# A change to a kernel

A Trainium2 kernel in raw Bass. Each change is traced through the code before it is run; then its result is given, and at the end why.

## The inputs

From the reference program:

~~~python
D_MODEL = 1024
BATCH = 1
SEQ = 1024
DEPTH = 1
DEC_BATCH = 8
DEC_SEQ = 4
PAST_LEN = 4096
PAGE_SIZE = 128
HEAD_DIM = 64
N_ATTN_HEADS = 8
N_MLSTM_HEADS = 4
N_HGRN_HEADS = 4
ATTN_WIDTH = N_ATTN_HEADS * HEAD_DIM
MLSTM_WIDTH = N_MLSTM_HEADS * HEAD_DIM
HGRN_WIDTH = N_HGRN_HEADS * HEAD_DIM
MIX_WIDTH = ATTN_WIDTH + MLSTM_WIDTH + HGRN_WIDTH
PROJ_SPLITS = (ATTN_WIDTH, ATTN_WIDTH, ATTN_WIDTH,
               MLSTM_WIDTH, MLSTM_WIDTH, MLSTM_WIDTH, MLSTM_WIDTH, N_MLSTM_HEADS, N_MLSTM_HEADS,
               HGRN_WIDTH, HGRN_WIDTH, HGRN_WIDTH, HGRN_WIDTH)
PROJ_WIDTH = 3 * ATTN_WIDTH + 4 * MLSTM_WIDTH + 2 * N_MLSTM_HEADS + 4 * HGRN_WIDTH
DILATED_PATTERNS = ((128, 1), (512, 4), (2048, 16))
MAX_WINDOW = 2048
QBLOCK = 128
N_REL_BUCKETS = 32
REL_MAX_DISTANCE = 2048
CONV_WIDTH = 4
MLSTM_CHUNK = 64
HGRN_CHUNK = 64
D_FF = 4 * D_MODEL
EPS = 1e-6
NEG_BIG = -1e30
kernel_name = 'hymba_dilated_mlstm_hgrn2_step'
~~~

The reference program's inputs, by name, type and shape:

~~~text
x_prompt: float32 [1, 1024, 1024]
x_sample: float32 [8, 4, 1024]
cache_attn_k: float32 [1, 8, 2048, 8, 64]
cache_attn_v: float32 [1, 8, 2048, 8, 64]
state_mlstm_conv: float32 [1, 8, 3, 512]
state_mlstm_C: float32 [1, 8, 4, 64, 64]
state_mlstm_n: float32 [1, 8, 4, 64]
state_mlstm_m: float32 [1, 8, 4]
state_hgrn_S: float32 [1, 8, 4, 64, 64]
rel_bias: float32 [32, 8]
g_mix: float32 [1, 1024]
w_in: float32 [1, 1024, 3592]
mlstm_gate_b: float32 [1, 2, 4]
mlstm_conv_w: float32 [1, 4, 512]
mlstm_norm_g: float32 [1, 256]
hgrn_lb_raw: float32 [1, 256]
hgrn_norm_g: float32 [1, 256]
w_out: float32 [1, 1024, 1024]
g_ffn: float32 [1, 1024]
w_up: float32 [1, 1024, 4096]
w_down: float32 [1, 4096, 1024]
g_final: float32 [1024]
~~~

## The kernel

This version passes the check below. Parts that the changes do not touch are left out, as marked.

~~~python
from contextlib import ExitStack
import numpy as np
import concourse.bass as bass
from concourse import mybir
ALU = mybir.AluOpType
ACT = mybir.ActivationFunctionType
AX = mybir.AxisListType
F32 = mybir.dt.float32
F32R = mybir.dt.float32r
F16 = mybir.dt.float16
P = 128
D = 1024
KD = D // P
S = 1024
NB, NT = 8, 4
NS = NB * NT
NTOK = S + NS
TG = NTOK // 3
H, E = 8, 64
HM = 4
NCH = S // P
NTILE = NCH + 1
# ... lines 23 to 27 left out
NLEV = 8
UW = 256
TOE = S + P - 1
NKEY = 4 * NFAR + 4 * P + NS
# ... lines 32 to 35 left out
def rows(i):
    return P if i < NCH else NS
def tile_tokens(i):
    return slice(i * P, i * P + rows(i))
def _bucket(dist):
    n = np.asarray(dist).astype(np.int32)
    scaled = np.log(np.maximum(n, 1) / 16) / np.log(2048 / 16)
# ... lines 43 to 101 left out
def program(nc, i_, o_):
    ctx = ExitStack()
    with ctx:
        def sb(name, shape):
            return ctx.enter_context(nc.sbuf_tensor(name, shape, F32))
        def sem(name):
            return ctx.enter_context(nc.semaphore(name))
        PS = ctx.enter_context(nc.psum_tensor("PS", [P, 8, 512], F32))
# ... lines 110 to 161 left out
        XH, XL = (place(n, at, 8448, F32R) for n, at in (("x_high", 30720), ("x_low", 39168)))
# ... lines 163 to 186 left out
        atts = view(R_atts, 0, a=4, s=NS)
# ... lines 188 to 193 left out
        mo = view(R_mo, 0, i=NTILE, n=256)
        hi = view(R_hi, 0, i=NTILE, n=256)
        hg = view(R_hg, 0, i=NTILE, n=256)
        ident = sb("ident", [P, P])
        gmix = sb("gmix", [P, KD])
        gffn = sb("gffn", [P, KD])
        gout = sb("gout", [P, KD])
# ... lines 201 to 205 left out
        stat = sb("stat", [P, 4, 12])
# ... lines 207 to 224 left out
        sumsq_ready, meansq_ready, rms_ready = sem("sumsq_ready"), sem("meansq_ready"), sem("rms_ready")
        xs_ready, xs_transposed = sem("xs_ready"), sem("xs_transposed")
        f_taken, f_high, f_split = sem("half_taken"), sem("half_high"), sem("half_split")
        chunk_high, chunk_split = sem("chunk_high"), sem("chunk_split")
# ... lines 229 to 244 left out
        def half(j, kk):
            return slice(4 * kk, 4 * kk + 4), tile_tokens(j)
        def last_tokens(i):
            return slice(i * P, (i + 1) * P) if i < NCH else slice(NTOK - P, NTOK)
        def product(pe, out, lhs, rhs, n):
            for k in range(n):
                (lh, ll), (rh, rl_) = lhs(k), rhs(k)
                pe.matmul(out, ll, rh, start=(k == 0), stop=False)
                pe.matmul(out, lh, rl_, start=False, stop=False)
                mm = pe.matmul(out, lh, rh, start=False, stop=(k == n - 1))
            return mm
        def product_by_columns(pe, out, terms):
            for n, (lhs, rhs) in enumerate(terms):
                w = rhs.shape[1] // 4
                for j in range(4):
                    mm = pe.matmul(out[32 * j:32 * j + 32], lhs, rhs[:, w * j:w * j + w],
                                   start=(n == 0), stop=(n == len(terms) - 1))
            return mm
# ... lines 263 to 418 left out
        W_CHUNKS = ([("g", None)] + [("t", c + n * P) for c in (MQ, MK, HQ, HF) for n in range(2)] +
# ... lines 420 to 422 left out
        NW = len(W_CHUNKS)
# ... lines 424 to 832 left out
        hrstd = sb("hrstd", [P, 2, NTILE, HM])
# ... lines 834 to 878 left out
        def d1_pe(pe, t):
# ... lines 880 to 901 left out
            def sums():
# ... lines 903 to 912 left out
                for h in (0, 2, 1, 3):
# ... lines 914 to 917 left out
                    else:
                        for b in range(NB):
                            mm = pe.matmul(o, masked_q(qm_flat[h // 2])[0][pt, b, :], Css[pt, b, h // 2, :],
# ... lines 921 to 923 left out
                for h in range(HM):
                    mm = pe.matmul(PS[0:r, 6, h * (E + 1):(h + 1) * (E + 1)], Wm[0:r, h, 0:r], vm[0:r, c, h, :],
                                   start=True, stop=True)
                if c < NCH:
                    for a in range(2):
                        mm = pe.matmul(PS[:, 7, a * 130:(a + 1) * 130],
# ... lines 930 to 932 left out
            def sample_update(a):
# ... lines 934 to 936 left out
                for b in range(NB):
                    mm = pe.matmul(PS[:, 2 + b // 2, (b % 2) * 130:(b % 2 + 1) * 130],
# ... lines 939 to 955 left out
        def d1_dve(dve, t):
            def col(c, g, n):
                return gcol[0:rows(c), c, g, :].unsqueeze(2).to_broadcast([rows(c), HM, n])
            def weights(c):
# ... lines 960 to 971 left out
                if c == NCH:
                    dve.wait_ge(m_kd, c + 1)
                    for h in range(HM):
                        ins = dve.tensor_tensor(kdm[0:NS, :, h, :], kd[0:NS, h, :].unsqueeze(1).to_broadcast([NS, NB, E]),
# ... lines 976 to 981 left out
            def outputs(c):
                r = rows(c)
                dve.wait_ge(g2, c + 1)
                if c < NCH:
                    for a, h2, pt in halves():
                        ins = dve.scalar_tensor_tensor(Cst[pt, a, :], Cst[pt, a, :], glc[pt, a, c:c + 1],
# ... lines 988 to 1035 left out
        X = [view(r, 0, l=NX, a=2, t=P) for r in R_x]
# ... lines 1037 to 1058 left out
        def d2_gps(pool, u):
# ... lines 1060 to 1097 left out
            if u == 4 * NCH - 3:
                pool.wait_ge(h_prod, NTILE)
                pool.wait_ge(h_zero, 1)
                for a in range(2):
                    ins = pool.tensor_copy(masked_q(hqm_flat[a])[1],
# ... lines 1103 to 1134 left out
        def d2_dve(dve, u):
# ... lines 1136 to 1148 left out
            def state(c):
                dve.wait_ge(ho_psum, c + 1)
                for a, h2, pt in halves():
                    ins = dve.scalar_tensor_tensor(Sst[pt, a, :], Sst[pt, a, :], eb[pt, a, c % 3:c % 3 + 1],
# ... lines 1153 to 1167 left out
            if u == 34:
                dve.wait_ge(kl_taken, NTILE)
                dve.wait_ge(ho_psum, NCH)
                dve.tensor_tensor(klm[0:NS], kl[0:NS, :].unsqueeze(1).to_broadcast([NS, NB, 256]),
                                  bmask2.unsqueeze(2).to_broadcast([NS, NB, 256]), ALU.mult).then_inc(h_masked, 1)
            if u >= 7 and u % 4 == 3:
                c = u // 4 - 1
                dve.wait_ge(ho_copied, c + 1)
                dve.tensor_reduce(hstat[0:rows(c), 1, c, :], osq[0:rows(c)], AX.X, ALU.add).then_inc(ho_taken, 1)
            if u == 38:
                for a in range(2):
                    dve.wait_ge(hu_psum, a + 1)
                    for h2 in range(2):
# ... lines 1181 to 1184 left out
                        dve.tensor_tensor(Sss[pt, :, a, :].rearrange("p (x y) e -> p x y e", y=4),
                                          tmpS[pt].rearrange("p (x y) e -> p x y e", y=4), upd, ALU.add).then_inc(h_upd, 1)
        def d2_pe(pe, u):
# ... lines 1188 to 1213 left out
            def apply(j):
# ... lines 1215 to 1230 left out
                if c < NCH:
                    mm = pe.matmul(o, X[c % 3][pt, NLEV - 1, a, 0:r], Sst[pt, a, :], start=False, stop=True)
                else:
                    pe.wait_ge(h_zero, 2)
                    for b in range(NB):
                        mm = pe.matmul(o, masked_q(hqm_flat[a])[0][pt, b, :], Sss[pt, b, a, :], start=False, stop=(b == NB - 1))
                mm.then_inc(inter_done, 1)
            def state(c):
                if c < NCH:
# ... lines 1240 to 1242 left out
                    for a in range(2):
                        mm = pe.matmul(PS[:, 7, 256 + a * P:256 + (a + 1) * P], kl[:, a * P:(a + 1) * P],
                                       hi[:, c, a * P:(a + 1) * P], start=True, stop=True)
                    mm.then_inc(ho_psum, 1)
                else:
                    pe.wait_ge(h_masked, 1)
                    for a in range(2):
                        for b in range(NB):
                            mm = pe.matmul(PS[:, 2 + 2 * a + b // 4, (b % 4) * P:(b % 4 + 1) * P], klm[0:NS, b, a * P:(a + 1) * P],
                                           hi[0:NS, c, a * P:(a + 1) * P], start=True, stop=True)
                        mm.then_inc(hu_psum, 1)
# ... lines 1254 to 1265 left out
        PT = [view(R_pt, n * S, k=NCH, q=P) for n in range(2)]
# ... lines 1267 to 1319 left out
        def phase_c_pe(pe):
            def scores(p):
# ... lines 1322 to 1325 left out
                for c in range(0, nk, 512):
                    for h2 in range(2):
                        part = slice(64 * h2, 64 * h2 + 64)
                        mm = pe.matmul(PS[:, 2 * h2 + c // 512, 0:min(512, nk - c)],
                                       aqk[part, hp, i * P:(i + 1) * P], aqk[part, 4 + hp, c:min(c + 512, nk)],
                                       start=True, stop=True)
                        if c + 512 >= nk:
                            mm.then_inc(s_psum, 1)
# ... lines 1334 to 1339 left out
            for n in range(2):
                mm = pe.matmul(PS[:, 4 + n, 0:NKEY // 2], rexp, keyrows[:, n * (NKEY // 2):(n + 1) * (NKEY // 2)],
                               start=True, stop=True)
            mm.then_inc(bkey_psum, 1)
            pe.wait_ge(bkey_ready, 2)
            for p in range(NP):
# ... lines 1346 to 1363 left out
                for k in range(i + 1):
                    for h2 in range(2):
                        mm = pe.matmul(PS[64 * h2:64 * h2 + 64, 6 + p % 2, 0:P], va[:, k, 2 * hp + h2, 0:E], PT[h2][:, k, :],
                                       start=(k == 0), stop=(k == i))
                mm.then_inc(o_psum, 1)
# ... lines 1369 to 1385 left out
        def phase_c_act(act):
# ... lines 1387 to 1395 left out
            for p in range(NP):
# ... lines 1397 to 1401 left out
                act.activation(mixa[:, hp, i * P:(i + 1) * P], PS[:, 6 + p % 2, 0:P], ACT.Copy).then_inc(o_taken, 1)
# ... lines 1403 to 1409 left out
        def phase_c_dve(dve):
            def biases(p):
# ... lines 1412 to 1419 left out
                for h2 in range(2):
# ... lines 1421 to 1423 left out
                    dve.tensor_tensor_reduce(PB[n % 6][:, 0:nk], scores, (GS[h2][:, 256 - nk:] if hp and i < 2 else G[h2][:, S - nk:]), -1.0, 3e38,
                                             ALU.add, ALU.min, negm[:, n % 6:n % 6 + 1]).then_inc(biased, 1)
# ... lines 1426 to 1434 left out
            for t in range(NT):
                pt = slice(32 * t, 32 * t + 32)
                ins = dve.tensor_copy(rexp[pt, :].rearrange("p (b h t) -> p b h t", b=4, h=H)[:, :, :, t],
                                      ra[pt, :].unsqueeze(1).to_broadcast([32, 4, H]))
            ins.then_inc(rexp_ready, 1)
# ... lines 1440 to 1444 left out
            for n in range(2):
                dve.tensor_tensor(R_bkey[n], PS[:, 4 + n, 0:NKEY // 2], keymask[:, n * (NKEY // 2):(n + 1) * (NKEY // 2)],
                                  ALU.add).then_inc(bkey_ready, 1)
# ... lines 1448 to 1455 left out
            for hp in range(4):
                for h2 in range(2):
                    pt = slice(64 * h2, 64 * h2 + 64)
                    ins = dve.tensor_copy(qblk[pt, hp, :, 2 * hp + h2, :], sample(aqk[pt, hp, :]))
# ... lines 1460 to 1510 left out
        def phase_e_pe(pe):
            for J in range(NJ + 1):
                if J < NJ:
                    g, k = J // NKT, J % NKT
                    for b in range(4):
# ... lines 1516 to 1519 left out
                        for a in range(4):
                            t = pe.transpose(PS[:, b, a * P:(a + 1) * P], cache[4 * g + b][:, k, a * P:(a + 1) * P],
                                             ident[:, :])
                        t.then_inc(kt_psum, 1)
                if J >= 1:
# ... lines 1525 to 1528 left out
                    for a in range(4):
                        for b in range(4):
                            mm = pe.matmul(PS[32 * b:32 * b + 32, bank, at_:at_ + P],
                                           qblk[:, a, 4 * g + b, :, :].rearrange("p h t -> p (h t)"),
                                           ktile[(J - 1) % 2][b][:, a, :], start=(a == 0), stop=(a == 3))
                    if k == NKT - 1:
                        for a in range(4):
                            mm = pe.matmul(PS[:, 5 + 2 * g, 3 * P:3 * P + NS],
                                           qblk[:, a, 4 * g:4 * g + 4, :, :].rearrange("p b h t -> p (b h t)"),
                                           knew[:, a, :], start=(a == 0), stop=(a == 3))
                    mm.then_inc(st_psum, 1)
            for g in range(2):
                pe.wait_ge(p_ready, g + 1)
                pe.wait_ge(st_taken, g + 1)
                for k in range(NKT + 1):
                    if k < NKT:
                        t = pe.transpose(PS[:, 4 + 2 * g + k // 4, (k % 4) * P:(k % 4 + 1) * P], pb[g][:, k * P:(k + 1) * P], ident[:, :])
                    else:
                        t = pe.transpose(PS[0:NS, 5 + 2 * g, 3 * P:4 * P], pb[g][:, k * P:NKEY], ident[:, :])
                t.then_inc(pk_psum, 1)
            for g in range(2):
# ... lines 1550 to 1553 left out
                for k in range(NKT + 1):
                    for b in range(4):
# ... lines 1556 to 1558 left out
                        else:
                            mm = pe.matmul(PS[32 * b:32 * b + 32, g, :], ptk[g][0:NS, k, 32 * b:32 * b + 32], vnew[0:NS, :],
                                           start=False, stop=True)
                mm.then_inc(ov_psum, 1)
                pe.wait_ge(ov_taken, g + 1)
                kt_copied(pe, NJ - 1, 2 + g)
                for a in range(4):
                    t = pe.transpose(PS[:, 2 + g, a * P:(a + 1) * P], eout[g][:, a * P:(a + 1) * P], ident[:, :])
# ... lines 1567 to 1572 left out
        def phase_e_act(act):
# ... lines 1574 to 1577 left out
            for J in range(NJ):
                for b in (0, 2):
                    take_kt(act, lambda o, s: act.activation(o, s, ACT.Copy), J, b)
# ... lines 1581 to 1583 left out
            for g in range(2):
                act.wait_ge(ov_psum, g + 1)
                act.activation(eout[g], PS[:, g, :], ACT.Copy).then_inc(ov_taken, 1)
        def phase_e_dve(dve):
            def scores(g):
                dve.wait_ge(st_psum, NKT * (g + 1))
                link("dve", dve, dve.tensor_copy(bkey[:, NKEY - NS:], bother[:, g, :]))
                dve.tensor_tensor_reduce(pb[g], PS[:, 4 + 2 * g:6 + 2 * g, :].rearrange("p a n -> p (a n)")[:, 0:NKEY], bkey,
                                         -1.0, 3e38, ALU.add, ALU.min, estat[:, g, 3:4]).then_inc(st_taken, 1)
# ... lines 1593 to 1603 left out
            for J in range(NJ):
                for b in (1, 3):
                    take_kt(dve, dve.tensor_copy, J, b)
                if J == 2:
                    dve.wait_ge(e_in, 112)
                    link("dve", dve, dve.tensor_tensor(bother, bother, bkey[:, NKEY - NS:].unsqueeze(1).to_broadcast([P, 2, NS]),
                                                       ALU.add))
# ... lines 1611 to 1618 left out
            for g in range(2):
                dve.wait_ge(eo_psum, g + 1)
                for h2 in range(2):
                    pt = slice(64 * h2, 64 * h2 + 64)
                    for a in range(4):
                        src = PS[pt, 2 + g, a * P:(a + 1) * P].rearrange("p (b h t) -> p b h t", b=4, t=NT)[:, :, 2 * a + h2, :]
                        dve.tensor_copy(atts[pt, a, 16 * g:16 * g + 16].rearrange("p (b t) -> p b t", t=NT), src)
        XH, XL = (view(x, 0, k=KD, t=NTOK) for x in (XH, XL))
        XHf = XH.bitcast(F32)
        x1 = view(R_x1, 0, i=NTILE, n=D)
        WOH = view(R_wo, 0, k=KD, n=D)
        def wo_low(k):
            return R_wo[:, 8192 + k * D:8192 + (k + 1) * D] if k < 4 else R_wo2[:, (k - 4) * D:(k - 3) * D]
        xr = view(R_xr, 0, k=KD, t=NS)
        tmp4, tmp4b = ([view(r, at + n * 512, k=4, t=P) for n in range(2)] for r, at in ((R_x1, NCH * D), (R_row, 0)))
        FB = 256
        NF = FB // P
# ... lines 1636 to 1640 left out
        CHUNKS = [(at(R_wo, k * D), wo_low(k), i_["w_out"][0, k * P:(k + 1) * P, :], at(R_x1, k * D))
                  for k in range(KD)]
        UP_CHUNKS, DOWN_CHUNKS = {}, {}
        for b in range(NBLK):
            UP_CHUNKS[b] = len(CHUNKS)
# ... lines 1646 to 1650 left out
            for f in range(NF):
                high = 2048 * f
                CHUNKS.append((at(R_down, high), at(R_down, high + 1024), wdn[NF * b + f],
# ... lines 1654 to 1657 left out
        def load_chunks(sp, first, last):
            for m in range(first, last):
                b, n = divmod(m - UP_CHUNKS[0], 4)
                if n < 2 and b >= 2:
                    sp.wait_ge(chunk_split, NW + m - 3)
                if n >= 2 and b >= 2:
                    sp.wait_ge(d_psum, ND * (b - 1))
                src = CHUNKS[m][2]
                dst = CHUNKS[m][3] if len(src.shape) == 2 else CHUNKS[m][3].rearrange("p (k n) -> p k n", k=src.shape[1])
                sp.dma_start(dst, src).then_inc(chunk_in[m % 8], 16)
        def chunk_high_part(act, m):
            act.wait_ge(chunk_in[m % 8], 16 * (m // 8 + 1))
            act.activation(CHUNKS[m][0], CHUNKS[m][3], ACT.Copy).then_inc(chunk_high, 1)
        def chunk_low_part(dve, m):
            dve.wait_ge(chunk_high, NW + m + 1)
            dve.tensor_tensor(CHUNKS[m][1], CHUNKS[m][3], CHUNKS[m][0].bitcast(F32), ALU.subtract).then_inc(chunk_split, 1)
        head_ms, head_rms, f_scaled, f_psum = sem("head_ms"), sem("head_rms"), sem("f_scaled"), sem("f_psum")
        PARTS = ((slice(0, P), slice(0, NCH)), (slice(0, NS), slice(NCH, NTILE)))
        def phase_f1_sync(sp):
            for i in range(NCH):
                sp.wait_ge(chunk_split, NW + i + 1)
# ... lines 1679 to 1756 stand in the diff
        token_psum = sem("token_psum")
# ... lines 1758 to 1794 stand in the diff
                    act.wait_ge(x1_ready, min(2 * i + 2, 2 * NCH + 1))
                    if i >= 2:
                        act.wait_ge(xs2_T, 2 * (i - 1))
                    n = D if i < NCH else 256
                    act.activation(xs2[i % 2][:, 0:n], x1[:, i, 0:n], ACT.Square, accum_out=stat[:, 0, i:i + 1]).then_inc(sumsq_ready, 1)
                    act.wait_ge(meansq_ready, NTILE + i + 1)
# ... lines 1801 to 1813 stand in the diff
                if i == NCH:
                    dve.wait_ge(token_psum, 1)
                dve.tensor_scalar(stat[:, 1, i:i + 1], sumsq, 1.0 / D, EPS,
                                  ALU.mult, ALU.add).then_inc(meansq_ready, 1)
                dve.wait_ge(rms_ready, NTILE + i + 1)
                link("dve", dve, dve.reciprocal(stat[:, 3, i:i + 1], stat[:, 2, i:i + 1]))
                dve.tensor_scalar(xs2[i % 2][:, 0:n], x1[:, i, 0:n], stat[:, 3, i:i + 1], None,
                                  ALU.mult).then_inc(xs2_ready, 1)
            dve.wait_ge(x1_in, 16 * NCH)
            for i in range(NTILE + 2):
# ... lines 1824 to 1843 stand in the diff
                            src, gain, dst = PS[:, kk, 0:P], gffn[:, kk::2], tmp4b[kk][:, :, P - NS:]
                        r = rows(j)
# ... lines 1846 to 1857 stand in the diff
        UHf = UH.bitcast(F32)
        u_pos = [R_upos[:, n * TG:(n + 1) * TG] for n in range(2)]
        u_sq = [R_usq[:, n * TG:(n + 1) * TG] for n in range(2)]
        grow, sqj3 = R_row, R_junk
        NU = 3 * NF
        ur, ur_ready = view(R_ur, 0, f=NF, t=NS), sem("ur_ready")
        u_psum, u_relu, u_squared, u_high, u_split = (sem("u_psum"), sem("u_relu"), sem("u_squared"), sem("u_high"),
                                                      sem("u_split"))
        d_taken = sem("d_taken")
# ... lines 1867 to 1872 stand in the diff
                             i_["g_final"][256 * j:256 * j + 256].rearrange("(o d) -> o d", o=1).to_broadcast([NS, 256])).then_inc(x1_in, 16)
            load_chunks(sp, DOWN_CHUNKS[0], len(CHUNKS))
            for i in range(NTILE):
                sp.wait_ge(y_ready, i + 1)
                if i < NCH:
                    sp.dma_start(o_["y_p"][0, i * P:(i + 1) * P, :], x1[:, i, :]).then_inc(y_stored, 16)
                else:
                    for j in range(4):
# ... lines 1881 to 1897 stand in the diff
                    pe.wait_ge(u_split, (b + 1) * NU - 3 + (ts.stop - 1) // TG + 1)
                    if i == NCH:
                        j = b * ND + 2 * i
                        pe.wait_ge(d_taken, j - 3)
                        pe.wait_ge(ur_ready, NF * (b + 1))
                        product_by_columns(pe, PS[:, 4 + j % 4, 0:256], [(ur[:, f], R_raw[2 * (b % 2) + f]) for f in range(NF)])\
                            .then_inc(d_psum, 1)
                        continue
                    for n in range(2):
                        j = b * ND + 2 * i + n
                        if j >= 4:
                            pe.wait_ge(d_taken, j - 3)
                        ns = slice(n * 512, (n + 1) * 512)
                        product(pe, PS[:, 4 + j % 4, :], lambda f: (UH[:, f, ts], UL[:, f, ts]),
                                lambda f: (down_w[:, f, 0, ns], down_w[:, f, 1, ns]), NF).then_inc(d_psum, 1)
            pe.wait_ge(sumsq_ready, 3 * NTILE)
            pe.matmul(PS[:, 0, 0:1], token_sum, stat[:, 0, NCH:NTILE], start=True, stop=True).then_inc(token_psum, 1)
        def phase_g_act(act):
            for b in range(NBLK):
# ... lines 1917 to 1924 stand in the diff
                    act.activation(u_sq[U % 2], u_pos[U % 2], ACT.Square).then_inc(u_squared, 1)
                    act.wait_ge(u_squared, U + 1)
                    act.activation(UH[:, f, g * TG:(g + 1) * TG], u_sq[U % 2], ACT.Copy).then_inc(u_high, 1)
                    if g == 2:
                        act.activation(ur[:, f], u_sq[U % 2][:, TG - NS:TG], ACT.Copy).then_inc(ur_ready, 1)
                    if u in UP_AT:
                        chunk_high_part(act, DOWN_CHUNKS[b] + UP_AT[u])
                if b + 1 < NBLK:
                    for c in range(2):
                        chunk_high_part(act, UP_CHUNKS[b + 1] + c)
            act.wait_ge(u_psum, NU * NBLK)
            for i in range(NTILE):
                act.wait_ge(d_taken, min((NBLK - 1) * ND + 2 * i + 2, NBLK * ND))
                n = D if i < NCH else 256
                act.activation(sqj3[:, 0:n], x1[:, i, 0:n], ACT.Square, accum_out=stat[:, 0, i:i + 1]).then_inc(sumsq_ready, 1)
                act.wait_ge(meansq_ready, 2 * NTILE + i + 1)
                act.activation(stat[:, 2, i:i + 1], stat[:, 1, i:i + 1], ACT.Sqrt).then_inc(rms_ready, 1)
        def phase_g_dve(dve):
            def final(i):
                dve.wait_ge(sumsq_ready, 2 * NTILE + i + 1)
                if i == NCH:
                    dve.wait_ge(token_psum, 2)
                dve.tensor_scalar(stat[:, 1, i:i + 1], stat[:, 0, i:i + 1] if i < NCH else PS[:, 0, 0:1], 1.0 / D, EPS,
                                  ALU.mult, ALU.add).then_inc(meansq_ready, 1)
                dve.wait_ge(rms_ready, 2 * NTILE + i + 1)
                link("dve", dve, dve.reciprocal(stat[:, 3, i:i + 1], stat[:, 2, i:i + 1]))
# ... lines 1951 to 1957 stand in the diff
            dve.wait_ge(x1_in, 16 * 18)
            for b in range(NBLK):
                for u in range(NU):
                    U = b * NU + u
# ... lines 1962 to 1968 stand in the diff
                        chunk_low_part(dve, DOWN_CHUNKS[b] + UP_AT[u - 1])
                piece_low(b * NU + NU - 1)
                for m in range(ND):
                    i, n = m // 2, m % 2
                    j = b * ND + m
                    dve.wait_ge(d_psum, j + 1)
                    part, w = (x1[:, i, n * 512:(n + 1) * 512], 512) if i < NCH else (x1s, 256)
                    dve.tensor_tensor(part, part, PS[:, 4 + j % 4, 0:w], ALU.add).then_inc(d_taken, 1)
                    if b + 1 < NBLK and m in DOWN_AT:
                        chunk_low_part(dve, UP_CHUNKS[b + 1] + DOWN_AT[m])
                    if b == NBLK - 1 and i and (n or i == NCH):
                        final(i - 1)
            final(NTILE - 1)
        PHASES = {
            "sync": [phase_a_sync, phase_b_sync, phase_c_sync, phase_e_sync, phase_f1_sync, phase_f2_sync, phase_g_sync],
            "gps": [phase_a_gps, phase_b_gps, None, None, phase_f1_gps, None, None],
            "act": [phase_a_act, phase_b_act, phase_c_act, phase_e_act, phase_f1_act, phase_f2_act, phase_g_act],
            "dve": [phase_a_dve, phase_b_dve, phase_c_dve, phase_e_dve, phase_f1_dve, phase_f2_dve, phase_g_dve],
            "pe": [phase_a_pe, phase_b_pe, phase_c_pe, phase_e_pe, phase_f1_pe, phase_f2_pe, phase_g_pe],
        }
        def run(eng, name):
# ... lines 1990 to 1996 stand in the diff
            run(sp, "sync")
        @block.gpsimd
        def _(pool):
            run(pool, "gps")
        @block.scalar
        def _(act):
            run(act, "act")
        @block.vector
        def _(dve):
            run(dve, "dve")
# ... lines 2007 to 2033 left out
~~~

## The check

Each version is built for the chip and then run in the instruction-level simulator with its race detector on. The run must end, and the outputs must be finite and agree with the reference within bounds. A version can fail by a data race, a semaphore race, a deadlock, NaN or inf, wrong values, a read of memory that it has not written, or a refusal by the build. The simulator fills memory that was never written with NaN and refuses most reads of bytes that still belong to an earlier tile.

## Change 1, to the kernel above

~~~diff
--- before.py
+++ after.py
@@ -1679,78 +1679,132 @@
                 sp.dma_start(x1[:, i, :], i_["x_prompt"][0, i * P:(i + 1) * P, :]).then_inc(x1_in, 16)
         def attended(j):
             return mixa[:, :, tile_tokens(j)] if j < NCH else atts
+        def after_f1(n):
+            return 2 * NTILE + n
+        def mix_order(j, kk):
+            return after_f1((2 * kk + j if j < 2 else 2 * j + kk) + 1)
         def phase_f1_act(act):
+            def mix_high(j, kk):
+                ks, ts = half(j, kk)
+                if kk:
+                    act.wait_ge(f_taken, after_f1(j + 1))
+                act.activation(XH[:, ks, ts], tmp4[j % 2] if kk else attended(j), ACT.Copy).then_inc(f_high, 1)
             for n, (pt, cs) in enumerate(PARTS):
                 act.wait_ge(head_ms, n + 1)
                 act.activation(hrstd[pt, :, cs, :], hstat[pt, :, cs, :], ACT.Sqrt).then_inc(head_rms, 1)
-            for j in range(NTILE):
-                if j < KD:
-                    chunk_high_part(act, j)
-                ks, ts = half(j, 0)
-                act.activation(XH[:, ks, ts], attended(j), ACT.Copy).then_inc(f_high, 1)
-            for j in range(NTILE):
-                ks, ts = half(j, 1)
-                act.wait_ge(f_taken, 2 * NTILE + j + 1)
-                act.activation(XH[:, ks, ts], tmp4[j % 2] if j < NCH else xr[:, 4:8], ACT.Copy).then_inc(f_high, 1)
+            for m in range(KD):
+                chunk_high_part(act, m)
+                if m < 2:
+                    mix_high(m, 0)
+                if m in (3, 5):
+                    mix_high(m // 2 - 1, 1)
+            for j in range(2, NCH):
+                for kk in range(2):
+                    mix_high(j, kk)
         def phase_f1_gps(pool):
-            for j in range(NTILE):
-                ks, ts = half(j, 0)
-                pool.wait_ge(f_high, 2 * NTILE + j + 1)
-                pool.tensor_tensor(XL[:, ks, ts], attended(j), XHf[:, ks, ts], ALU.subtract)
-            for j in range(NTILE):
-                ks, ts = half(j, 1)
-                pool.wait_ge(f_high, 3 * NTILE + j + 1)
-                pool.tensor_tensor(XL[:, ks, ts], tmp4[j % 2] if j < NCH else xr[:, 4:8], XHf[:, ks, ts], ALU.subtract)\
+            def mix_low(j, kk):
+                ks, ts = half(j, kk)
+                pool.wait_ge(f_high, mix_order(j, kk))
+                pool.tensor_tensor(XL[:, ks, ts], tmp4[j % 2] if kk else attended(j), XHf[:, ks, ts], ALU.subtract)\
                     .then_inc(f_split, 1)
+            for kk in range(2):
+                for j in range(2):
+                    mix_low(j, kk)
+            for j in range(2, NCH):
+                for kk in range(2):
+                    mix_low(j, kk)
         def phase_f1_dve(dve):
+            def scaled(i):
+                r = rows(i)
+                for w in range(2):
+                    part = (mo, hg)[w][0:r, i, :].rearrange("p (h e) -> p h e", e=E)
+                    ins = dve.tensor_tensor(part, part, hrstd[0:r, w, i, :].unsqueeze(2).to_broadcast([r, HM, E]), ALU.mult)
+                ins.then_inc(f_scaled, 1)
+            def with_gain(j):
+                dve.wait_ge(f_psum, j + 1)
+                if 2 <= j < NCH:
+                    dve.wait_ge(f_split, mix_order(j - 2, 1))
+                dst = tmp4[j % 2] if j < NCH else xr[:, 4:8]
+                dve.tensor_tensor(dst, PS[:, j % 2, :].rearrange("p (k t) -> p k t", t=P)[:, :, 0:rows(j)],
+                                  gout[:, 4:8].unsqueeze(2).to_broadcast([P, 4, rows(j)]), ALU.mult).then_inc(f_taken, 1)
             for pt, cs in PARTS:
                 dve.tensor_scalar(hstat[pt, :, cs, :], hstat[pt, :, cs, :], 1.0 / E, EPS, ALU.mult, ALU.add)\
                    .then_inc(head_ms, 1)
-            dve.tensor_copy(xr[:, 0:4], atts)
             for n, (pt, cs) in enumerate(PARTS):
                 dve.wait_ge(head_rms, n + 1)
                 link("dve", dve, dve.reciprocal(hrstd[pt, :, cs, :], hrstd[pt, :, cs, :]))
-            for i in range(NTILE + 2):
-                if i < NTILE:
-                    r = rows(i)
-                    for w in range(2):
-                        part = (mo, hg)[w][0:r, i, :].rearrange("p (h e) -> p h e", e=E)
-                        ins = dve.tensor_tensor(part, part, hrstd[0:r, w, i, :].unsqueeze(2).to_broadcast([r, HM, E]), ALU.mult)
-                    ins.then_inc(f_scaled, 1)
-                if i == 1:
-                    for m in range(KD):
-                        chunk_low_part(dve, m)
-                if i >= 2:
-                    j = i - 2
-                    dve.wait_ge(f_psum, j + 1)
-                    if j >= 2:
-                        dve.wait_ge(f_split, 2 * NTILE + j - 1)
-                    dve.tensor_tensor(tmp4[j % 2][:, :, 0:P] if j < NCH else xr[:, 4:8], PS[:, j % 2, :].rearrange("p (k t) -> p k t", t=P)[:, :, 0:rows(j)],
-                                      gout[:, 4:8].unsqueeze(2).to_broadcast([P, 4, rows(j)]), ALU.mult).then_inc(f_taken, 1)
+            scaled(0)
+            scaled(1)
+            chunk_low_part(dve, 0)
+            chunk_low_part(dve, 1)
+            with_gain(0)
+            chunk_low_part(dve, 2)
+            with_gain(1)
+            chunk_low_part(dve, 3)
+            scaled(2)
+            chunk_low_part(dve, 4)
+            scaled(3)
+            chunk_low_part(dve, 5)
+            chunk_low_part(dve, 6)
+            with_gain(2)
+            chunk_low_part(dve, 7)
+            with_gain(3)
+            for i in (4, 6):
+                scaled(i)
+                scaled(i + 1)
+                with_gain(i)
+                with_gain(i + 1)
+            scaled(NCH)
+            dve.tensor_copy(xr[:, 0:4], atts)
+            with_gain(NCH)
+        def f1_transposed(pe, i):
+            r = rows(i)
+            pe.wait_ge(f_scaled, i + 1)
+            if i >= 2:
+                pe.wait_ge(f_taken, after_f1(i - 1))
+            for k in range(4):
+                t = pe.transpose(PS[:, i % 2, k * P:k * P + r], (mo, hg)[k // 2][0:r, i, k % 2 * P:(k % 2 + 1) * P],
+                                 ident[0:r, 0:r])
+            t.then_inc(f_psum, 1)
         def phase_f1_pe(pe):
-            for i in range(NTILE):
-                r = rows(i)
-                pe.wait_ge(f_scaled, i + 1)
-                if i >= 2:
-                    pe.wait_ge(f_taken, 2 * NTILE + i - 1)
-                for k in range(4):
-                    t = pe.transpose(PS[:, i % 2, k * P:k * P + r], (mo, hg)[k // 2][0:r, i, k % 2 * P:(k % 2 + 1) * P],
-                                     ident[0:r, 0:r])
-                t.then_inc(f_psum, 1)
-                if i in (3, 6):
-                    output_projection(pe, i // 3 - 1)
+            f1_transposed(pe, 0)
+            f1_transposed(pe, 1)
+            for k in range(KD):
+                if k % 4 == 0:
+                    pe.wait_ge(f_split, mix_order(1, k // 4))
+                if k in (5, 6):
+                    f1_transposed(pe, k - 3)
+                pe.wait_ge(chunk_split, NW + k + 1)
+                for i in range(2):
+                    for n in range(2):
+                        projection_step(pe, i, n, k)
+            f1_transposed(pe, 4)
+            f1_transposed(pe, 5)
+            output_projection(pe, 2)
+        def op_bank(i, n):
+            return {0: 4, 1: 6, 2: 2}.get(i, 4 + 2 * ((i + 1) % 2)) + n
+        def projection_step(pe, i, n, k):
+            ts, ns = tile_tokens(i), slice(n * 512, (n + 1) * 512)
+            out = PS[:, op_bank(i, n), :]
+            pe.matmul(out, XL[:, k, ts], WOH[:, k, ns], start=(k == 0), stop=False)
+            pe.matmul(out, XH[:, k, ts], wo_low(k)[:, ns], start=False, stop=False)
+            mm = pe.matmul(out, XH[:, k, ts], WOH[:, k, ns], start=False, stop=(k == KD - 1))
+            if k == KD - 1:
+                mm.then_inc(op_psum, 1)
         def output_projection(pe, i):
-            pe.wait_ge(chunk_split, NW + KD)
-            pe.wait_ge(f_split, 2 * NTILE + i + 1)
-            ts = tile_tokens(i)
             if i == NCH:
-                product_by_columns(pe, PS[:, 4, 0:256], [(xr[:, k], w.bitcast(F32)) for k in range(KD) for w in (WOH[:, k], wo_low(k))])\
+                pe.wait_ge(f_taken, after_f1(NTILE))
+                product_by_columns(pe, PS[:, op_bank(i, 0), 0:256],
+                                   [(xr[:, k], w.bitcast(F32)) for k in range(KD) for w in (WOH[:, k], wo_low(k))])\
                     .then_inc(op_psum, 1)
                 return
+            pe.wait_ge(f_split, mix_order(i if i < 4 else NCH - 1, 1))
             for n in range(2):
-                ns = slice(n * 512, (n + 1) * 512)
-                product(pe, PS[:, 4 + 2 * (i % 2) + n, :], lambda k: (XH[:, k, ts], XL[:, k, ts]),
-                        lambda k: (WOH[:, k, ns], wo_low(k)[:, ns]), KD).then_inc(op_psum, 1)
+                for k in range(KD):
+                    projection_step(pe, i, n, k)
+                if i == 2 and n == 0:
+                    for j in range(6, NTILE):
+                        f1_transposed(pe, j)
         xs2 = [R_xs2[:, n * D:(n + 1) * D] for n in range(2)]
         x1_in = sem("x1_in")
         x1s, g_sample, token_sum = x1[:, NCH, 0:256], x1[:, NCH, 256:512], x1[:, NCH, 512:640]
@@ -1758,37 +1812,53 @@
         op_psum, x1_ready, xs2_ready, xs2_T = sem("op_psum"), sem("x1_ready"), sem("xs2_ready"), sem("xs2_T")
         def phase_f2_sync(sp):
             sp.wait_ge(x1_in, 16 * NCH)
-            sp.wait_ge(op_psum, 6)
+            sp.wait_ge(op_psum, 10)
+            load_chunks(sp, UP_CHUNKS[0], UP_CHUNKS[0] + 2)
             sp.dma_start(token_sum, const("c_token_sum")).then_inc(x1_in, 16)
             for j in range(4):
                 sp.dma_start(x1s[32 * j:32 * j + 32], i_["x_sample"].rearrange("b t d -> (b t) d")[:, 256 * j:256 * j + 256])\
                   .then_inc(x1_in, 16)
-            load_chunks(sp, UP_CHUNKS[0], UP_CHUNKS[0] + 2)
+        F2 = 2 * NTILE + 2 * NCH
         def phase_f2_pe(pe):
-            pe.wait_ge(f_taken, 3 * NTILE)
-            pe.wait_ge(f_split, 3 * NTILE)
-            for i in range(2, NTILE + 2):
-                if i < NTILE:
+            def project(i):
+                if i < 5:
+                    pe.wait_ge(x1_ready, 2 * (i - 2))
+                else:
                     pe.wait_ge(x1_ready, 2 * (i - 1))
-                    output_projection(pe, i)
-                if i >= 2:
-                    j = i - 2
-                    pe.wait_ge(xs2_ready, j + 1)
-                    if j >= 2:
-                        pe.wait_ge(f_taken, 3 * NTILE + 2 * (j - 1))
-                    if j == NCH:
-                        for kk in range(2):
-                            pe.transpose(PS[:, kk, 0:P], xs2[0][:, kk * P:(kk + 1) * P], ident[:, :]).then_inc(xs2_T, 1)
-                        continue
-                    for k in range(KD):
-                        t = pe.transpose(PS[:, 2 * (j % 2) + k // 4, (k % 4) * P:(k % 4 + 1) * P],
-                                         xs2[j % 2][:, k * P:(k + 1) * P], ident[:, :])
-                        if k % 4 == 3:
-                            t.then_inc(xs2_T, 1)
-                if i == NCH:
-                    pe.wait_ge(x1_in, 16 * 13)
-                    pe.wait_ge(sumsq_ready, 2 * NTILE)
-                    pe.matmul(PS[:, 7, 0:1], token_sum, stat[:, 0, i:i + 1], start=True, stop=True).then_inc(token_psum, 1)
+                output_projection(pe, i)
+            def normalised_transposed(j):
+                pe.wait_ge(xs2_ready, j + 1)
+                if j < 2:
+                    pe.wait_ge(f_taken, 3 * NTILE)
+                    pe.wait_ge(x1_ready, 6 * j)
+                else:
+                    pe.wait_ge(f_taken, 3 * NTILE + 2 * (j - 1))
+                if j == NCH:
+                    for kk in range(2):
+                        pe.transpose(PS[:, kk, 0:P], xs2[0][:, kk * P:(kk + 1) * P], ident[:, :]).then_inc(xs2_T, 1)
+                    return
+                for k in range(KD):
+                    t = pe.transpose(PS[:, 2 * (j % 2) + k // 4, (k % 4) * P:(k % 4 + 1) * P],
+                                     xs2[j % 2][:, k * P:(k + 1) * P], ident[:, :])
+                    if k % 4 == 3:
+                        t.then_inc(xs2_T, 1)
+            project(3)
+            normalised_transposed(0)
+            project(4)
+            normalised_transposed(1)
+            project(5)
+            normalised_transposed(2)
+            normalised_transposed(3)
+            for i in (6, 7, 8):
+                project(i)
+                normalised_transposed(i - 2)
+            hidden_piece(pe, 0, 0)
+            pe.wait_ge(x1_in, 16 * 13)
+            pe.wait_ge(sumsq_ready, 2 * NTILE)
+            pe.matmul(PS[:, 7, 0:1], token_sum, stat[:, 0, NCH:NTILE], start=True, stop=True).then_inc(token_psum, 1)
+            normalised_transposed(NCH - 1)
+            hidden_piece(pe, 0, 1)
+            normalised_transposed(NCH)
         def phase_f2_act(act):
             for i in range(NTILE + 2):
                 if i < NTILE:
@@ -1801,13 +1871,13 @@
                     act.activation(stat[:, 2, i:i + 1], stat[:, 1, i:i + 1], ACT.Sqrt).then_inc(rms_ready, 1)
                 if i >= 2:
                     j = i - 2
-                    act.wait_ge(op_psum, min(2 * (j + 2), 2 * NCH + 1))
+                    act.wait_ge(op_psum, min(2 * (j + 1), 2 * NCH + 1))
                     for kk in range(2):
                         act.wait_ge(f_taken, 3 * NTILE + 2 * j + kk + 1)
                         ks, ts = half(j, kk) if j < NCH else (slice(kk, KD, 2), tile_tokens(j))
                         act.activation(XH[:, ks, ts], tmp4b[kk][:, :, P - rows(j):], ACT.Copy).then_inc(f_high, 1)
-                    if j in (2, 5):
-                        chunk_high_part(act, UP_CHUNKS[0] + j // 3)
+                    if j in (3, 5):
+                        chunk_high_part(act, UP_CHUNKS[0] + j // 4)
         def phase_f2_dve(dve):
             def normalise(i, sumsq, n):
                 dve.wait_ge(sumsq_ready, NTILE + i + 1)
@@ -1824,20 +1894,20 @@
                 if i == NCH:
                     dve.wait_ge(x1_in, 16 * 13)
                     dve.wait_ge(op_psum, 2 * NCH + 1)
-                    dve.tensor_tensor(x1s, x1s, PS[:, 4, 0:256], ALU.add).then_inc(x1_ready, 1)
+                    dve.tensor_tensor(x1s, x1s, PS[:, op_bank(i, 0), 0:256], ALU.add).then_inc(x1_ready, 1)
                     normalise(i, PS[:, 7, 0:1], 256)
                 if i < NCH:
                     for n in range(2):
                         dve.wait_ge(op_psum, 2 * i + n + 1)
                         part = x1[:, i, n * 512:(n + 1) * 512]
-                        dve.tensor_tensor(part, part, PS[:, 4 + 2 * (i % 2) + n, :], ALU.add).then_inc(x1_ready, 1)
+                        dve.tensor_tensor(part, part, PS[:, op_bank(i, n), :], ALU.add).then_inc(x1_ready, 1)
                     normalise(i, stat[:, 0, i:i + 1], D)
                 if i >= 2:
                     j = i - 2
                     for kk in range(2):
                         dve.wait_ge(xs2_T, 2 * j + kk + 1)
                         if j:
-                            dve.wait_ge(f_split, 3 * NTILE + 2 * j - 1 + kk)
+                            dve.wait_ge(f_split, F2 + 2 * j - 1 + kk)
                         if j < NCH:
                             src, gain, dst = PS[:, 2 * (j % 2) + kk, :], gffn[:, 4 * kk:4 * kk + 4], tmp4b[kk]
                         else:
@@ -1846,12 +1916,12 @@
                         dve.tensor_tensor(dst, src.rearrange("p (k t) -> p k t", t=r), gain.unsqueeze(2).to_broadcast([P, 4, r]),
                                           ALU.mult).then_inc(f_taken, 1)
                     for kk in range(2):
-                        dve.wait_ge(f_high, 4 * NTILE + 2 * j + kk + 1)
+                        dve.wait_ge(f_high, F2 + 2 * j + kk + 1)
                         ks, ts = half(j, kk) if j < NCH else (slice(kk, KD, 2), tile_tokens(j))
                         dve.tensor_tensor(XL[:, ks, ts], tmp4b[kk][:, :, P - rows(j):], XHf[:, ks, ts], ALU.subtract)\
                            .then_inc(f_split, 1)
-                    if j in (2, 5):
-                        chunk_low_part(dve, UP_CHUNKS[0] + j // 3)
+                    if j in (3, 5):
+                        chunk_low_part(dve, UP_CHUNKS[0] + j // 4)
         up_w = [view(r, 0, c=2, s=2, k=4, n=FB) for r in R_up]
         down_w = view(R_down, 0, f=NF, s=2, d=D)
         UH, UL = (view(R_u, n * NF * NTOK, f=NF, t=NTOK) for n in range(2))
@@ -1867,6 +1937,8 @@
         y_ready, y_stored = sem("y_ready"), sem("y_stored")
         UP_AT, DOWN_AT = {0: 0, 2: 1}, {3: 0, 9: 1}
         def phase_g_sync(sp):
+            sp.wait_ge(op_psum, 2 * NCH + 1)
+            sp.wait_ge(f_split, F2 + 2 * NTILE)
             sp.dma_start(grow, i_["g_final"].rearrange("(o d) -> o d", o=1).to_broadcast([P, D])).then_inc(x1_in, 16)
             for j in range(4):
                 sp.dma_start(g_sample[32 * j:32 * j + 32],
@@ -1881,17 +1953,29 @@
                         sp.dma_start(o_["y_s"].rearrange("b t d -> (b t) d")[:, 256 * j:256 * j + 256],
                                      x1s[32 * j:32 * j + 32]).then_inc(y_stored, 16)
             sp.wait_ge(y_stored, 16 * (NCH + 4))
+        def piece(U):
+            u = U % NU
+            return (u % NF, u // NF) if U < NU else (u // 3, u % 3)
+        def u_bank(U):
+            return U + 4 if U < 2 else U % 4
+        def hidden_piece(pe, b, u):
+            U = b * NU + u
+            f, g = piece(U)
+            if U < 2:
+                pe.wait_ge(chunk_split, NW + UP_CHUNKS[0] + 2)
+                pe.wait_ge(x1_ready, 2 * NCH)
+            if U < NU:
+                pe.wait_ge(f_split, F2 + (6, 12, 2 * NTILE)[g])
+            if U >= 4:
+                pe.wait_ge(u_relu, U - 3)
+            fs, ts = slice(f * P, (f + 1) * P), slice(g * TG, (g + 1) * TG)
+            product(pe, PS[:, u_bank(U), 0:TG], lambda k: (up_w[b % 2][:, k // 4, 0, k % 4, fs], up_w[b % 2][:, k // 4, 1, k % 4, fs]),
+                    lambda k: (XH[:, k, ts], XL[:, k, ts]), KD).then_inc(u_psum, 1)
         def phase_g_pe(pe):
             for b in range(NBLK):
                 pe.wait_ge(chunk_split, NW + UP_CHUNKS[b] + 2)
-                for u in range(NU):
-                    f, g = u // 3, u % 3
-                    U = b * NU + u
-                    if U >= 4:
-                        pe.wait_ge(u_relu, U - 3)
-                    fs, ts = slice(f * P, (f + 1) * P), slice(g * TG, (g + 1) * TG)
-                    product(pe, PS[:, U % 4, 0:TG], lambda k: (up_w[b % 2][:, k // 4, 0, k % 4, fs], up_w[b % 2][:, k // 4, 1, k % 4, fs]),
-                            lambda k: (XH[:, k, ts], XL[:, k, ts]), KD).then_inc(u_psum, 1)
+                for u in range(0 if b else 2, NU):
+                    hidden_piece(pe, b, u)
                 pe.wait_ge(chunk_split, NW + DOWN_CHUNKS[b] + NF)
                 for i in range(NTILE):
                     ts = tile_tokens(i)
@@ -1917,8 +2001,8 @@
                 if b:
                     act.wait_ge(d_psum, ND * b)
                 for u in range(NU):
-                    f, g = u // 3, u % 3
                     U = b * NU + u
+                    f, g = piece(U)
                     act.wait_ge(u_relu, U + 1)
                     if U >= 2:
                         act.wait_ge(u_split, U - 1)
@@ -1951,7 +2035,7 @@
                 y, gain = (x1[:, i, :], grow) if i < NCH else (x1s, g_sample)
                 dve.scalar_tensor_tensor(y, y, stat[:, 3, i:i + 1], gain, ALU.mult, ALU.mult).then_inc(y_ready, 1)
             def piece_low(U):
-                f, g = U % NU // 3, U % 3
+                f, g = piece(U)
                 dve.wait_ge(u_high, U + 1)
                 dve.tensor_tensor(UL[:, f, g * TG:(g + 1) * TG], u_sq[U % 2], UHf[:, f, g * TG:(g + 1) * TG],
                                   ALU.subtract).then_inc(u_split, 1)
@@ -1962,7 +2046,7 @@
                     dve.wait_ge(u_psum, U + 1)
                     if U >= 2:
                         dve.wait_ge(u_squared, U - 1)
-                    dve.tensor_scalar(u_pos[U % 2], PS[:, U % 4, 0:TG], 0.0, None, ALU.max).then_inc(u_relu, 1)
+                    dve.tensor_scalar(u_pos[U % 2], PS[:, u_bank(U), 0:TG], 0.0, None, ALU.max).then_inc(u_relu, 1)
                     if u:
                         piece_low(U - 1)
                     if u - 1 in UP_AT:
@@ -1990,7 +2074,7 @@
             for n, f in enumerate(PHASES[name]):
                 if f is not None:
                     f(eng)
-                if n != 4:
+                if n not in (4, 5):
                     barrier(eng, name)
         @block.sync
         def _(sp):
~~~

### Trace

1. Hunks in order.
- F1: the mixer split is reordered. Tile 8 leaves XH/XL; `f_high` and `f_split` each rise 16, and `mix_order` gives the targets. Projections of tiles 0 and 1 go k by k, and `op_bank` renames the PSUM banks.
- F2 sync: the `op_psum` threshold goes 6 to 10, and UP loads move first.
- F2 PE: an explicit schedule with two hidden pieces pulled in.
- F2 act/dve: `op_psum` thresholds, the `F2` base, UP chunks at j = 3 and 5.
- G sync: two waits added. G PE: `piece`, `u_bank`, `hidden_piece`, loop from u = 2. G act/dve: the same maps.
- `run`: `if n not in (4, 5)` drops the barrier between F2 and G.

2. F1 counts, with base 18. `mix_order` gives (0,0)=19, (1,0)=20, (0,1)=21, (1,1)=22, (2,0)=23, up to (7,1)=34. Act issues mix_high(0,0) at m=0, (1,0) at m=1, (0,1) at m=3, (1,1) at m=5, then pairs. Pool follows the same order. F2 = 18+16 = 34 agrees, and `f_taken` ends at 27.

3. Can F1 stall? DVE `with_gain(2)` needs `f_psum` 3 and `f_split` 21. PE issues transpose 2 at k=5, after `chunk_split` NW+5 and `f_split` 22. Pool reaches 22 after act's m=5, which needs `with_gain(1)`, and that needs only chunk 2. Transpose 3 at k=6 follows `chunk_split` NW+6. DVE issues chunk_low 5 and 6 before `with_gain(2)`, and chunk_low 7 after it. PE waits for NW+8 only at k=7. No cycle.

4. tmp4 lies where tile 8 of x1 lies. Can `token_sum` or x1s land on live tmp4? Sync waits `op_psum` 10, i.e. tile 4 projected, and project(4) waits `f_split` 34. That closes it if 34 means pool finished; see step 5.

5. Who can raise `f_split` to 34? Pool raises 19..34 and DVE raises it in F2. DVE's first F2 increment follows `xs2_T` 1 and `f_high` 35. PE's normalised_transposed(0) waits `xs2_ready` 1 and `f_taken` 27, and project(3) before it waits only `f_split` 26. DVE itself waited for 30 in `with_gain(7)`. So pool's last four increments are not ordered with DVE's two for j=0, and PE's wait for 34 in project(4) could be met by 32 plus 2. This is a possible semaphore race. It needs pool to lag behind `project(3)` and several DVE operations.

6. F2 projection banks. Tiles use 4/5, 6/7, 2/3, 4/5, 6/7, 4/5, 6/7, 4/5, then 6. project(3) waits `x1_ready` 2 (tile 0 read), project(4) waits 4, project(5) waits 8, project(8) waits 14. normalised_transposed(1) into banks 2/3 waits 6, so tile 2 has been taken. Each is covered.

7. hidden_piece(0,0) goes to bank 4 and (0,1) to bank 5. `pe.wait_ge(x1_ready, 2 * NCH)` = 16 covers tile 7's banks. Group g=0 reads tokens 0..351, in tiles 0..2, and waits F2+6. DVE finishes the second UP chunk at j=5 (i=7), which needs only transposes already issued. The token sum in bank 7 waits `sumsq_ready` 18, which follows `x1_ready` 17. No stall here.

8. Now the F2/G boundary with no barrier. PE's tail is normalised_transposed(7), hidden_piece(0,1), normalised_transposed(8). For j=7 the output is `PS[:, 2 * (j % 2) + k // 4, ...]`, banks 2 and 3. For j=8 PE waits `f_taken` 27+2*7 = 41.
DVE raises `f_taken` to 28, 29 at j=0 and to 40, 41 at j=6. So 41 proves tile 6 was taken and says nothing of tile 7, whose reads make 42 and 43. `xs2_ready` 9 comes from DVE at i=8, before j=6.

9. Next on PE is `for u in range(0 if b else 2, NU)`, so U=2. `piece(2)` = (0,1) and `u_bank(2)` = 2. Its waits are `chunk_split` NW+UP+2, already met, and `f_split` F2+12 = 46, which tile 5 satisfied. `x1_ready` is waited only for U<2 and `u_relu` only for U>=4. Then `product` writes `PS[:, 2, 0:352]` with start=True.
Does another line make DVE's j=7 read of bank 2 come first? DVE reads `PS[:, 2 * (j % 2) + kk, :]` at i=9. Between `f_taken` 41 and that read it waits for act's two XH copies and does two XL subtractions. PE has only two small transposes in that time. No wait joins them. U=3 and bank 3 have the same gap; only g=2 would have waited for F2+18 = 52.
The Trainium skill's PSUM page says that a TensorE write and a VectorE access on one bank and quadrant at once collide, and that a start clears bits and overwrites. Tile 7's transposed values are overwritten or read during the write.

10. Other G boundary places. Sync's `grow` lands in R_row, tmp4b's memory, after `f_split` 52, so tmp4b is finished. x1_in increments also follow the 208 waits. u=4 goes to bank 0 after `u_relu` 1, which DVE raises after F2, so bank 0 is safe. The aliases of R_u and R_upos are in left-out lines.

11. Ranking. Step 9 has no ordering edge, and on the likely timing PE reaches bank 2 before DVE has read it. Step 5 is met earlier in program order but needs a late pool, or a checker that rejects unordered increments. The unordered access to PSUM banks 2 and 3 is the more certain fault. The forecast is a data race on bank 2 between `hidden_piece(pe, 0, 2)` and DVE's tile-7 read; the semaphore race on `f_split` is the alternative.

Verdict before the run: it fails with a data race (chance of passing: 4 in 100).

### Result

The version failed with a semaphore race.

~~~text
SemaphoreRace: DVE (I-4689) increments semaphore 112:half_split from 34 to 35 and is not ordered after PE (I-11750)'s wait for it >= 34, which can be met by Pool (I-1032) (incremented it to 31), Pool (I-1034) (incremented it to 32), Pool (I-1036) (incremented it to 33), Pool (I-1038) (incremented it to 34) and also by Pool (I-1032) (incremented it to 31), Pool (I-1034) (incremented it to 32), Pool (I-1036) (incremented it to 33) and this update: on hardware the wait may pass after either.
~~~

## Trying a fix

Step 5 found it: `half_split` is `f_split`; PE's wait for 34 is `project(4)`'s, Pool's 31 to 34 end `mix_low`, DVE's 34 to 35 is tile 0's. DVE must first wait for `F2`. Step 9's PSUM gap also needs `f_taken` 43 before pieces 2 and 3.

~~~diff
--- before.py
+++ after.py
@@ -1907,6 +1907,5 @@
                     for kk in range(2):
                         dve.wait_ge(xs2_T, 2 * j + kk + 1)
-                        if j:
-                            dve.wait_ge(f_split, F2 + 2 * j - 1 + kk)
+                        dve.wait_ge(f_split, F2 + max(2 * j - 1 + kk, 0))
                         if j < NCH:
                             src, gain, dst = PS[:, 2 * (j % 2) + kk, :], gffn[:, 4 * kk:4 * kk + 4], tmp4b[kk]
@@ -1967,4 +1966,6 @@
             if U < NU:
                 pe.wait_ge(f_split, F2 + (6, 12, 2 * NTILE)[g])
+            if U in (2, 3):
+                pe.wait_ge(f_taken, 3 * NTILE + 2 * NCH)
             if U >= 4:
                 pe.wait_ge(u_relu, U - 3)
~~~

DVE's increments to 35 and beyond now follow Pool's 34, so the PE wait has one meaning. Pool needs nothing from F2, so the new wait cannot close a cycle. Count 43 proves that DVE has read banks 2 and 3 of tile 7, whose transposes PE has already issued. The remaining risk is memory shared across the missing F2/G barrier in left-out lines, though the waits through DVE likely cover it. Chance of passing: 84 in 100.

The patched version passed the check.

The pass confirms that DVE's new wait gives PE's 34 one meaning. The wait for 43 closes the gap of step 9 by the code, but no run tested it alone; 42 would do for U = 2. The patch cures the fault (it was not run on a chip). It gives up DVE's freedom to run ahead of Pool at tile 0, in its PSUM reads too, though only its increments need the order, and PE's freedom to start U = 2 before bank 3 has been read. The "must" of the try is too strict: a PE wait for `F2` ahead of `normalised_transposed(0)` would also order DVE's increments. The forecast's remark on left-out memory is a guess.

## Why change 1 failed

An increment that a wait did not count is safe if it is ordered after the wait or after the increments that the wait counted. Tile 0's increment in F2 was ordered after neither. Before the change, `pe.wait_ge(f_split, 3 * NTILE)` stood ahead of all F2 PE work, so `xs2_T`, and DVE behind it, came after Pool.

A chip can be harmed. An early pass of `project(4)` lets `op_psum` reach 10, and the `token_sum` DMA then writes columns 512:640 of x1 tile 8. These lie in `tmp4[1]`, which Pool may still be reading for tile 7. The Trainium skill's architecture page says that engines synchronise only through semaphores. The projections' XL is safe: tiles 4 and 5 need at most 30, and tile 6 onward follows DVE's wait for 36.

The trace in hindsight. Step 11 ranked step 5 second because it "needs a late pool", and the last sentence of step 5 makes the same mistake. A semaphore race needs no likely timing, only a missing order, and this one is met at DVE's first F2 increment, long before PE's U = 2 write to bank 2.

Step 4's closure depended on 34 meaning Pool alone; after step 5 it should have been reopened for `tmp4[1]`.

Step 9's missing edge is real by the code, but its timing claim is unsupported. `hidden_piece(pe, 0, 1)` stands between `normalised_transposed(7)` and `normalised_transposed(8)`, so DVE may read bank 2 during that product, and 41 may be met before PE asks. "On the likely timing" in step 11 falls with it. No run reported that race.

To carry over. When a phase's start wait on a semaphore shared by two producers is moved later, check that the second producer's first increment still comes after that wait, or after the increments that the wait counts. Rank a missing order by where it is first met, not by how late an engine must run.
